# Completion counts published by the activation engine for output-projection and feed-forward accumulator tiles that bypass the small buffer

A Trainium2 kernel in raw Bass, reviewed for correctness before it was run.

## The reference

~~~python
import jax, jax.numpy as jnp
from jax import lax
import numpy as np
import math
D_MODEL = 2048
BATCH = 1
SEQ = 256
DEPTH = 1
GLA_HEADS = 4
GLA_KEY_DIM = D_MODEL // 2
GLA_VALUE_DIM = D_MODEL
GLA_HEAD_K = GLA_KEY_DIM // GLA_HEADS
GLA_HEAD_V = GLA_VALUE_DIM // GLA_HEADS
GK_RANK = 16
GATE_LOGIT_NORMALIZER = 16.0
CHUNK = 64
CONV_WIDTH = D_MODEL
CONV_K = 3
FFN_HIDDEN = ((8 * D_MODEL + 3 * 256 - 1) // (3 * 256)) * 256
EPS = 1e-6
IN_SPLITS = [
    GLA_KEY_DIM,
    GLA_KEY_DIM,
    GLA_VALUE_DIM,
    GLA_VALUE_DIM,
    GK_RANK,
    CONV_WIDTH,
    CONV_WIDTH,
    CONV_WIDTH,
    D_MODEL,
    D_MODEL,
]
IN_COLS = int(sum(IN_SPLITS))
SPLIT_IDX = [int(i) for i in np.cumsum(IN_SPLITS)[:-1]]
def rmsnorm(x, w):
    xf = x.astype(jnp.float32)
    y = xf * lax.rsqrt(jnp.mean(xf * xf, axis=-1, keepdims=True) + EPS)
    return (y * w.astype(jnp.float32)).astype(x.dtype)
def gla_chunked(q, k, v, log_g):
    b_, s, h, dk = q.shape
    dv = v.shape[-1]
    n = s // CHUNK
    f32 = jnp.float32
    def chunks(t):
        return t.astype(f32).reshape(b_, n, CHUNK, h, t.shape[-1]).transpose(1, 0, 3, 2, 4)
    qc = chunks(q) * (dk ** -0.5)
    kc = chunks(k)
    vc = chunks(v)
    gc = chunks(log_g)
    bcum = jnp.cumsum(gc, axis=3)
    b_last = bcum[..., -1:, :]
    q_dec = qc * jnp.exp(bcum)
    k_dec = kc * jnp.exp(-bcum)
    k_to_end = kc * jnp.exp(b_last - bcum)
    causal = jnp.tril(jnp.ones((CHUNK, CHUNK), dtype=bool))
    scores = jnp.einsum('nbhik,nbhjk->nbhij', q_dec, k_dec)
    scores = jnp.where(causal, scores, 0.0)
    o_intra = jnp.einsum('nbhij,nbhjv->nbhiv', scores, vc)
    def step(state, inp):
        q_d, k_e, v_n, decay = inp
        o_inter = jnp.einsum('bhik,bhkv->bhiv', q_d, state)
        state = state * decay[:, :, 0, :, None] + jnp.einsum('bhjk,bhjv->bhkv', k_e, v_n)
        return state, o_inter
    state0 = jnp.zeros((b_, h, dk, dv), f32)
    _, o_inter = lax.scan(step, state0, (q_dec, k_to_end, vc, jnp.exp(b_last)))
    o = o_intra + o_inter
    return o.transpose(1, 0, 3, 2, 4).reshape(b_, s, h, dv)
def causal_depthwise_conv(u, w):
    s = u.shape[1]
    up = jnp.pad(u, ((0, 0), (CONV_K - 1, 0), (0, 0)))
    return sum(up[:, j:j + s, :] * w[j] for j in range(CONV_K))
def hybrid_mixer(h, w_in, w_gk_up, b_gk_up, gla_norm_w, conv_w, w_out):
    b_, s, _ = h.shape
    proj = jnp.einsum('bsd,de->bse', h, w_in)
    (q, k, v, g_out, gk_low, gate_b, gate_c, xc, merge_a, merge_b) = jnp.split(proj, SPLIT_IDX, axis=-1)
    gk = jnp.einsum('bsr,rk->bsk', gk_low, w_gk_up) + b_gk_up
    log_g = jax.nn.log_sigmoid(gk.astype(jnp.float32)) / GATE_LOGIT_NORMALIZER
    o = gla_chunked(q.reshape(b_, s, GLA_HEADS, GLA_HEAD_K),
                    k.reshape(b_, s, GLA_HEADS, GLA_HEAD_K),
                    v.reshape(b_, s, GLA_HEADS, GLA_HEAD_V),
                    log_g.reshape(b_, s, GLA_HEADS, GLA_HEAD_K))
    o = rmsnorm(o, gla_norm_w).astype(h.dtype)
    y_a = (o * jax.nn.silu(g_out.reshape(b_, s, GLA_HEADS, GLA_HEAD_V))).reshape(b_, s, GLA_VALUE_DIM)
    y_b = gate_b * causal_depthwise_conv(gate_c * xc, conv_w)
    merged = jax.nn.sigmoid(merge_a) * y_a + jax.nn.sigmoid(merge_b) * y_b
    return jnp.einsum('bse,ed->bsd', merged, w_out)
def swiglu(h, w_gate_up, w_down):
    gu = jnp.einsum('bsd,df->bsf', h, w_gate_up)
    gate, up = jnp.split(gu, [FFN_HIDDEN], axis=-1)
    return jnp.einsum('bsf,fd->bsd', jax.nn.silu(gate) * up, w_down)
def first_inputs(seed: int = 0) -> dict:
    key = jax.random.key(seed)
    ks = jax.random.split(key, 12)
    f32 = jnp.float32
    nrm = lambda k, shape, scale: jax.random.normal(k, shape, f32) * scale
    return {
        "x": nrm(ks[0], (BATCH, SEQ, D_MODEL), 1.0),
        "mix_norm_w": 1.0 + nrm(ks[1], (DEPTH, D_MODEL), 0.02),
        "w_in": nrm(ks[2], (DEPTH, D_MODEL, IN_COLS), D_MODEL ** -0.5),
        "w_gk_up": nrm(ks[3], (DEPTH, GK_RANK, GLA_KEY_DIM), GK_RANK ** -0.5),
        "b_gk_up": nrm(ks[4], (DEPTH, GLA_KEY_DIM), 0.1),
        "gla_norm_w": 1.0 + nrm(ks[5], (DEPTH, GLA_HEAD_V), 0.02),
        "conv_w": nrm(ks[6], (DEPTH, CONV_K, CONV_WIDTH), CONV_K ** -0.5),
        "w_out": nrm(ks[7], (DEPTH, D_MODEL, D_MODEL), D_MODEL ** -0.5),
        "ffn_norm_w": 1.0 + nrm(ks[8], (DEPTH, D_MODEL), 0.02),
        "w_gate_up": nrm(ks[9], (DEPTH, D_MODEL, 2 * FFN_HIDDEN), D_MODEL ** -0.5),
        "w_down": nrm(ks[10], (DEPTH, FFN_HIDDEN, D_MODEL), FFN_HIDDEN ** -0.5),
        "final_norm_w": 1.0 + nrm(ks[11], (D_MODEL,), 0.02),
    }
def first_block(x, mix_norm_w, w_in, w_gk_up, b_gk_up, gla_norm_w, conv_w, w_out,
              ffn_norm_w, w_gate_up, w_down, final_norm_w):
    h = x
    for l in range(DEPTH):
        h = h + hybrid_mixer(rmsnorm(h, mix_norm_w[l]), w_in[l], w_gk_up[l], b_gk_up[l],
                             gla_norm_w[l], conv_w[l], w_out[l])
        h = h + swiglu(rmsnorm(h, ffn_norm_w[l]), w_gate_up[l], w_down[l])
    return rmsnorm(h, final_norm_w)
HYENA_WIDTH = 1024
CONV_WIDTH_2 = 3
FILTER_EMB_DIM = 33
FILTER_HIDDEN = 64
DECAY_TARGET = 1e-2
FAST_DECAY_PCT = 0.3
SLOW_DECAY_PCT = 1.5
DECAY_SHIFT = 0.05
N_HEADS = 8
QK_NOPE_DIM = 128
QK_ROPE_DIM = 64
V_HEAD_DIM = 128
Q_LORA_RANK = 512
KV_LORA_RANK = 256
ROPE_THETA = 10000.0
Q_BLOCK = 128
ATTN_WIDTH = N_HEADS * V_HEAD_DIM
MIX_WIDTH = HYENA_WIDTH + ATTN_WIDTH
IN_PROJ_WIDTH = 3 * HYENA_WIDTH + Q_LORA_RANK + KV_LORA_RANK + QK_ROPE_DIM
D_FF = 5632
NORM_EPS = 1e-6
def _rmsnorm(x, gain):
    xf = x.astype(jnp.float32)
    y = xf * lax.rsqrt(jnp.mean(xf * xf, axis=-1, keepdims=True) + NORM_EPS)
    return (y * gain.astype(jnp.float32)).astype(x.dtype)
def _dwconv_centred(x, w, b):
    k = w.shape[0]
    half = k // 2
    s = x.shape[1]
    xp = jnp.pad(x, ((0, 0), (half, half), (0, 0)))
    return sum(xp[:, j:j + s] * w[j] for j in range(k)) + b
def _position_features(L):
    t = jnp.linspace(0.0, 1.0, L, dtype=jnp.float32)[:, None]
    bands = (FILTER_EMB_DIM - 1) // 2
    w = 2.0 * math.pi * jnp.arange(L, dtype=jnp.float32) / L
    f = jnp.linspace(1e-4, bands - 1, bands, dtype=jnp.float32)
    ang = w[:, None] * f[None, :]
    return t, jnp.concatenate([t, jnp.cos(ang), -jnp.sin(ang)], axis=-1)
def _implicit_filters(t, z, w1, b1, fr1, w2, b2, fr2, w3):
    f32 = jnp.float32
    L = t.shape[0]
    h = jnp.sin(fr1.astype(f32) * (z @ w1.astype(f32) + b1.astype(f32)))
    h = jnp.sin(fr2.astype(f32) * (h @ w2.astype(f32) + b2.astype(f32)))
    h = h @ w3.astype(f32)
    max_decay = math.log(DECAY_TARGET) / FAST_DECAY_PCT
    min_decay = math.log(DECAY_TARGET) / SLOW_DECAY_PCT
    deltas = jnp.abs(jnp.linspace(min_decay, max_decay, HYENA_WIDTH, dtype=f32))
    window = jnp.exp(-t * deltas[None, :]) + DECAY_SHIFT
    h = h.reshape(L, 2, HYENA_WIDTH) * window[:, None, :]
    h_fwd, h_bwd = h[:, 0], h[:, 1]
    return jnp.concatenate([h_fwd, jnp.zeros((1, HYENA_WIDTH), f32), h_bwd[1:][::-1]], axis=0)
def _bidir_long_conv(u, k2, bias):
    L = u.shape[1]
    n = 2 * L
    uf = jnp.fft.rfft(u.astype(jnp.float32), n=n, axis=1)
    kf = jnp.fft.rfft(k2, n=n, axis=0)
    y = jnp.fft.irfft(uf * kf[None], n=n, axis=1)[:, :L]
    return (y + u.astype(jnp.float32) * bias.astype(jnp.float32)).astype(u.dtype)
def _rope(x, cos, sin):
    x1, x2 = jnp.split(x, 2, axis=-1)
    return x * cos + jnp.concatenate([-x2, x1], axis=-1) * sin
def _mla(c_q, c_kv, k_pe, q_norm_gain, w_uq, kv_norm_gain, w_ukv, cos, sin):
    B, S, _ = c_q.shape
    dqk = QK_NOPE_DIM + QK_ROPE_DIM
    q = (_rmsnorm(c_q, q_norm_gain) @ w_uq).reshape(B, S, N_HEADS, dqk)
    q_nope, q_pe = q[..., :QK_NOPE_DIM], q[..., QK_NOPE_DIM:]
    kv = (_rmsnorm(c_kv, kv_norm_gain) @ w_ukv).reshape(B, S, N_HEADS, QK_NOPE_DIM + V_HEAD_DIM)
    k_nope, v = kv[..., :QK_NOPE_DIM], kv[..., QK_NOPE_DIM:]
    q_pe = _rope(q_pe, cos[:, None, :], sin[:, None, :])
    k_pe = _rope(k_pe, cos, sin)
    q = jnp.concatenate([q_nope, q_pe], axis=-1)
    k = jnp.concatenate([k_nope, jnp.broadcast_to(k_pe[:, :, None, :], (B, S, N_HEADS, QK_ROPE_DIM))], axis=-1)
    scale = dqk ** -0.5
    nb = S // Q_BLOCK
    qb = q.reshape(B, nb, Q_BLOCK, N_HEADS, dqk).transpose(1, 0, 2, 3, 4)
    def attend(q_blk):
        s = jnp.einsum('bqhd,bkhd->bhqk', q_blk, k).astype(jnp.float32) * scale
        p = jax.nn.softmax(s, axis=-1).astype(v.dtype)
        return jnp.einsum('bhqk,bkhd->bqhd', p, v)
    o = lax.map(attend, qb)
    return o.transpose(1, 0, 2, 3, 4).reshape(B, S, ATTN_WIDTH)
def second_inputs(seed: int = 0) -> dict:
    key = jax.random.key(seed)
    ks = jax.random.split(key, 32)
    f32 = jnp.float32
    def nrm(k, shape, scale):
        return jax.random.normal(k, shape, f32) * scale
    def gain(k, n):
        return 1.0 + 0.05 * jax.random.normal(k, (DEPTH, n), f32)
    return {
        "x": nrm(ks[0], (BATCH, SEQ, D_MODEL), 1.0),
        "pre_mix_gain": gain(ks[1], D_MODEL),
        "w_in": nrm(ks[2], (DEPTH, D_MODEL, IN_PROJ_WIDTH), D_MODEL ** -0.5),
        "hyena_conv_w": nrm(ks[3], (DEPTH, CONV_WIDTH_2, 3 * HYENA_WIDTH), CONV_WIDTH_2 ** -0.5),
        "hyena_conv_b": nrm(ks[4], (DEPTH, 3 * HYENA_WIDTH), 0.02),
        "filt_w1": nrm(ks[5], (DEPTH, FILTER_EMB_DIM, FILTER_HIDDEN), FILTER_EMB_DIM ** -0.5),
        "filt_b1": nrm(ks[6], (DEPTH, FILTER_HIDDEN), 0.02),
        "filt_freq1": 1.0 + 0.1 * jax.random.normal(ks[7], (DEPTH, FILTER_HIDDEN), f32),
        "filt_w2": nrm(ks[8], (DEPTH, FILTER_HIDDEN, FILTER_HIDDEN), FILTER_HIDDEN ** -0.5),
        "filt_b2": nrm(ks[9], (DEPTH, FILTER_HIDDEN), 0.02),
        "filt_freq2": 1.0 + 0.1 * jax.random.normal(ks[10], (DEPTH, FILTER_HIDDEN), f32),
        "filt_w3": nrm(ks[11], (DEPTH, FILTER_HIDDEN, 2 * HYENA_WIDTH), FILTER_HIDDEN ** -0.5),
        "hyena_bias": nrm(ks[12], (DEPTH, HYENA_WIDTH), 0.5),
        "q_norm_gain": gain(ks[13], Q_LORA_RANK),
        "w_uq": nrm(ks[14], (DEPTH, Q_LORA_RANK, N_HEADS * (QK_NOPE_DIM + QK_ROPE_DIM)), Q_LORA_RANK ** -0.5),
        "kv_norm_gain": gain(ks[15], KV_LORA_RANK),
        "w_ukv": nrm(ks[16], (DEPTH, KV_LORA_RANK, N_HEADS * (QK_NOPE_DIM + V_HEAD_DIM)), KV_LORA_RANK ** -0.5),
        "hyena_out_gain": gain(ks[17], HYENA_WIDTH),
        "attn_out_gain": gain(ks[18], ATTN_WIDTH),
        "w_out": nrm(ks[19], (DEPTH, MIX_WIDTH, D_MODEL), MIX_WIDTH ** -0.5),
        "post_mix_gain": gain(ks[20], D_MODEL),
        "pre_ffn_gain": gain(ks[21], D_MODEL),
        "w_up": nrm(ks[22], (DEPTH, D_MODEL, 2 * D_FF), D_MODEL ** -0.5),
        "ffn_conv_w": nrm(ks[23], (DEPTH, CONV_WIDTH_2, D_FF), CONV_WIDTH_2 ** -0.5),
        "ffn_conv_b": nrm(ks[24], (DEPTH, D_FF), 0.02),
        "w_down": nrm(ks[25], (DEPTH, D_FF, D_MODEL), D_FF ** -0.5),
        "post_ffn_gain": gain(ks[26], D_MODEL),
    }
def second_block(x, pre_mix_gain, w_in, hyena_conv_w, hyena_conv_b, filt_w1, filt_b1, filt_freq1,
              filt_w2, filt_b2, filt_freq2, filt_w3, hyena_bias, q_norm_gain, w_uq, kv_norm_gain,
              w_ukv, hyena_out_gain, attn_out_gain, w_out, post_mix_gain, pre_ffn_gain, w_up,
              ffn_conv_w, ffn_conv_b, w_down, post_ffn_gain):
    B, S, _ = x.shape
    pos = jnp.arange(S, dtype=jnp.float32)
    inv_freq = 1.0 / (ROPE_THETA ** (jnp.arange(0, QK_ROPE_DIM, 2, dtype=jnp.float32) / QK_ROPE_DIM))
    ang = pos[:, None] * inv_freq[None, :]
    ang = jnp.concatenate([ang, ang], axis=-1)
    cos = jnp.cos(ang).astype(x.dtype)
    sin = jnp.sin(ang).astype(x.dtype)
    t, z = _position_features(S)
    h = x
    for l in range(DEPTH):
        xn = _rmsnorm(h, pre_mix_gain[l])
        proj = xn @ w_in[l]
        o1 = 3 * HYENA_WIDTH
        o2 = o1 + Q_LORA_RANK
        o3 = o2 + KV_LORA_RANK
        xh, c_q, c_kv, k_pe = proj[..., :o1], proj[..., o1:o2], proj[..., o2:o3], proj[..., o3:]
        xh = _dwconv_centred(xh, hyena_conv_w[l], hyena_conv_b[l])
        x0 = xh[..., :HYENA_WIDTH]
        x1 = xh[..., HYENA_WIDTH:2 * HYENA_WIDTH]
        v = xh[..., 2 * HYENA_WIDTH:]
        k2 = _implicit_filters(t, z, filt_w1[l], filt_b1[l], filt_freq1[l], filt_w2[l], filt_b2[l],
                               filt_freq2[l], filt_w3[l])
        y_hyena = x0 * _bidir_long_conv(x1 * v, k2, hyena_bias[l])
        y_attn = _mla(c_q, c_kv, k_pe, q_norm_gain[l], w_uq[l], kv_norm_gain[l], w_ukv[l], cos, sin)
        mixed = jnp.concatenate([_rmsnorm(y_hyena, hyena_out_gain[l]),
                                 _rmsnorm(y_attn, attn_out_gain[l])], axis=-1) @ w_out[l]
        h = h + _rmsnorm(mixed, post_mix_gain[l])
        hn = _rmsnorm(h, pre_ffn_gain[l])
        gu = hn @ w_up[l]
        g = _dwconv_centred(gu[..., :D_FF], ffn_conv_w[l], ffn_conv_b[l])
        u = gu[..., D_FF:]
        f = (jax.nn.gelu(g, approximate=True) * u) @ w_down[l]
        h = h + _rmsnorm(f, post_ffn_gain[l])
    return h
def setup_inputs(seed=0):
    out = dict(first_inputs(seed))
    for name, value in second_inputs(seed + 1).items():
        if name != "x":
            out[name + "_2"] = value
    return out
def reference(
    x, mix_norm_w, w_in, w_gk_up, b_gk_up, gla_norm_w, conv_w, w_out, ffn_norm_w, w_gate_up,
    w_down, final_norm_w, pre_mix_gain_2, w_in_2, hyena_conv_w_2, hyena_conv_b_2, filt_w1_2,
    filt_b1_2, filt_freq1_2, filt_w2_2, filt_b2_2, filt_freq2_2, filt_w3_2, hyena_bias_2,
    q_norm_gain_2, w_uq_2, kv_norm_gain_2, w_ukv_2, hyena_out_gain_2, attn_out_gain_2, w_out_2,
    post_mix_gain_2, pre_ffn_gain_2, w_up_2, ffn_conv_w_2, ffn_conv_b_2, w_down_2,
    post_ffn_gain_2,
):
    x = first_block(
        x, mix_norm_w, w_in, w_gk_up, b_gk_up, gla_norm_w, conv_w, w_out, ffn_norm_w, w_gate_up,
        w_down, final_norm_w,
    )
    return second_block(
        x, pre_mix_gain_2, w_in_2, hyena_conv_w_2, hyena_conv_b_2, filt_w1_2, filt_b1_2,
        filt_freq1_2, filt_w2_2, filt_b2_2, filt_freq2_2, filt_w3_2, hyena_bias_2,
        q_norm_gain_2, w_uq_2, kv_norm_gain_2, w_ukv_2, hyena_out_gain_2, attn_out_gain_2,
        w_out_2, post_mix_gain_2, pre_ffn_gain_2, w_up_2, ffn_conv_w_2, ffn_conv_b_2, w_down_2,
        post_ffn_gain_2,
    )
_drawn_inputs = setup_inputs
def setup_inputs(seed=0):
    import zlib
    import numpy as np
    out = dict(_drawn_inputs(seed))
    spreads = {}
    factors = {'b_gk_up': 2.764,
     'gla_norm_w': 5.776,
     'ffn_norm_w': 2.753,
     'hyena_conv_b_2': 2.846,
     'filt_b1_2': 3.19,
     'filt_b2_2': 2.746,
     'ffn_conv_b_2': 4.978}
    for name, (base, spread) in spreads.items():
        noise = np.random.default_rng([zlib.crc32(name.encode()), seed]).standard_normal(out[name].shape)
        drawn = base * np.exp(spread * noise) if base else spread * noise
        out[name] = __import__('jax').numpy.asarray(drawn.astype(out[name].dtype))
    for name, factor in factors.items():
        out[name] = (out[name] * factor).astype(out[name].dtype)
    return out
~~~

## The kernel before

This version deadlocked:

~~~text
DeadlockException: Deadlock detected!
simulate(): machine quiescent with 6 timeline(s) still parked — deadlock:
  core 0 I-12180: parked on SemWait { wait: SyncWait { sync_type: semaphore, id: 115, ant_name: Some("acc_free"), wait_mode: sem_ge_reg, wait_value: None, wait_reg: Some("PE_tmp_12176") }, receive_overhead_ns: 12 }
  core 0 I-13721: parked on SemWait { wait: SyncWait { sync_type: semaphore, id: 96, ant_name: Some("barrier_Pool_Activation_PE_DVE_SP_gather"), wait_mode: sem_ge_imm, wait_value: Some(4), wait_reg: None }, receive_overhead_ns: 8 }
  core 0 I-13759: parked on SemWait { wait: SyncWait { sync_type: semaphore, id: 111, ant_name: Some("lo_made"), wait_mode: sem_ge_reg, wait_value: None, wait_reg: Some("SP_tmp_653") }, receive_overhead_ns: 0 }
  core 0 I-2960: parked on SemWait { wait: SyncWait { sync_type: semaphore, id: 119, ant_name: Some("gate_in"), wait_mode: sem_ge_imm, wait_value: Some(79), wait_reg: None }, receive_overhead_ns: 8 }
  core 0 I-2963: parked on DeviceAcquire { device: Engine { engine: Activation, component: WAIT_STAGE }, role: OTHER, parts: DeviceParts { mask: 65535, mode: 0 } }
  core 0 I-6551: parked on SemWait { wait: SyncWait { sync_type: semaphore, id: 114, ant_name: Some("small_made"), wait_mode: sem_ge_imm, wait_value: Some(331), wait_reg: None }, receive_overhead_ns: 11 }
  Core 0: DVE waits for ACT, ACT waits for DVE.
  The program has branches, so an instruction said to be still to come may never run.
[cut]
~~~

Parts that the change does not touch are left out, as marked.

~~~python
from contextlib import ExitStack, contextmanager
import numpy as np
import concourse.bass as bass
from concourse import mybir
F32 = mybir.dt.float32
F32R = mybir.dt.float32r
ALU = mybir.AluOpType
ACT = mybir.ActivationFunctionType
AX = mybir.AxisListType
P = 128
D = 2048
S = 256
DT = D // P
EPS = 1e-6
FF = 5632
FT = FF // P
GROUPS = 2
GT = FT // GROUPS
KD = GT // 2
RAW = 4
SPLIT = 2
HEADS = 4
DK = 256
DV = 512
CH = 64
NCH = S // CH
RANK = 16
VEC = {}
# ... lines 29 to 38 left out
NVEC = _at
U_QKV, N_QKV = 0, 33
U_CONV, N_CONV = 33, 64
U_OUT, N_OUT = 97, 32
U_WO = 129
U_FF1 = 145
FF_UNITS = 2 * GT + 2 * DT
U_V = 17
T_V = 17
T_CONV = T_V + 2 * HEADS
T_OUT = T_CONV + N_CONV
T_WO = T_OUT + N_OUT
T_FF1 = T_WO + DT
FF_TILES = 2 * GT + DT
# ... lines 53 to 68 left out
def k_blocks(u, run=0):
# ... lines 70 to 78 left out
    inside = u - U_FF1
    return KD if 0 <= inside < GROUPS * FF_UNITS and inside % FF_UNITS >= 2 * GT else DT
ROUNDER = 1.5 * 2.0 ** 23
TURN = (6.28125, float(np.float32(2 * np.pi - 6.28125)))
PI_BELOW = 3.1415925
GATE_NORM = 16.0
POOL_WO = 1 + 2 * DT
POOL_FF1 = POOL_WO + 2 + 4 * DT
HY = 1024
HT = HY // P
LQ, LKV = 512, 256
QT, KVT = LQ // P, LKV // P
NH = 8
ROPE = 64
QK_SCALE = (P + ROPE) ** -0.5
EMB, FILT = 33, 64
U_LAT = U_FF1 + GROUPS * FF_UNITS
U_HY = U_LAT + QT + KVT + 1
N_HY = 4
U_UQ = U_HY + N_HY
U_UK = U_UQ + 3
U_UV = U_UK + 2
# ... lines 101 to 103 left out
COLS = 4
DOWN = 6
FF2_UNITS = 2 * GT + COLS * DOWN
FF2_TILES = 2 * GT + 2 * COLS
N_UNITS = U_FF2 + GROUPS * FF2_UNITS
T_LAT = T_FF1 + GROUPS * FF_TILES
T_HY = T_LAT + QT + KVT + 1
T_UQ = T_HY + N_HY
T_UK = T_UQ + 12
T_UV = T_UK + 8
# ... lines 114 to 116 left out
V_LAT = 3 * DT + FT
V_MIX = V_LAT + DT
V_FF2 = V_MIX
G_FF2 = 2 * DT + 2 + FT
def build_program(nc, d, out):
    ctx = ExitStack()
    with ctx:
# ... lines 124 to 126 left out
        KB = 1024
# ... lines 128 to 141 left out
        A = misc + 12 * KB
# ... lines 143 to 183 left out
        B = A + 74 * KB + 512
# ... lines 185 to 190 left out
        XA = 80 * KB
# ... lines 192 to 232 left out
        USED_TOP = A + 83 * KB + 292
        assert base + USED_TOP <= nc.sbuf_usable_end, (base + USED_TOP, nc.sbuf_usable_end)
        acc = ctx.enter_context(nc.psum_tensor("acc", [P, 4, 512], F32))
        aux = ctx.enter_context(nc.psum_tensor("aux", [P, 4, 512], F32))
        def sem(name):
            return ctx.enter_context(nc.semaphore(name))
# ... lines 239 to 245 left out
        lo_used = sem("lo_used")
        small_made = sem("small_made")
        acc_free = sem("acc_free")
        op_f32 = sem("op_f32")
# ... lines 250 to 360 left out
        LATENTS = ((0, QT), (QT, QT + KVT))
# ... lines 362 to 377 left out
        def _(sp):
# ... lines 379 to 396 left out
            load(U_WO, d["w_out"], 16, 2048)
            for g in range(GROUPS):
                load(U_FF1 + g * FF_UNITS, d["w_gate_up"][g], 2 * GT, 2048)
                load(U_FF1 + g * FF_UNITS + 2 * GT, d["w_down"][g], 2 * DT, KD * P)
# ... lines 401 to 433 left out
            load(U_FF2 + 4, d["w_up"][0][4:], 2 * GT - 4, 2048)
            for g in range(GROUPS):
                u0 = U_FF2 + g * FF2_UNITS
                if g:
# ... lines 438 to 450 left out
        def _(act):
# ... lines 452 to 457 left out
            def settle():
                act.sem_inc(act_settled, 1)
            def split(u, run=0):
                if k_blocks(u, run) is None:
# ... lines 462 to 469 left out
            def mixed(t, run, done, n=1):
# ... lines 471 to 473 left out
                if n == 1:
                    act.activation(small[:, b % 2], acc[:, b, S:2 * S], ACT.Copy).then_inc(small_made, 1)
                else:
                    act.activation(small[:], acc[:, b:b + 2, S:2 * S], ACT.Copy).then_inc(small_made, 2)
            def prepare(function):
                step.wait()
# ... lines 480 to 517 left out
            with act.Fori(0, HEADS // 2) as i:
                for g in range(2):
# ... lines 520 to 524 left out
                    for c in range(2):
                        act.activation(v_tok[:, bass.ds(2 * i + g, 1), c], acc[:, bank(T_V + 2 * g + c)], ACT.Copy,
                                       scale=rstd_t[:, c:c + 1]).then_inc(small_made, 1)
            def head_part(hd, slot):
                if slot == 3:
# ... lines 530 to 559 left out
                for p in range(2):
                    u = U_OUT + 2 * p
                    split(u + 2, 4 * i)
                    split(u + 3, 4 * i)
                    mixed(T_OUT + 2 * p, 4 * i, 4 * i + (u + 2), 2)
                    act.wait_ge(gate_in, 2 * i + (DT + 3 + p))
                    act.activation(tmp[:, 2:4], tmp[:, 0:2], ACT.Sigmoid).then_inc(gate_out, 1)
                    act.wait_ge(op_f32, 2 * i + (DT + 1 + p))
                    settle()
                    act.activation(xb[:, bass.ds(2 * i + p, 1), 0:S], yb[:, bass.ds(2 * i + p, 1)], ACT.Copy).then_inc(op_hi, 1)
            with act.Fori(0, DT // 4) as i:
                for j in range(4):
                    u = U_WO + j
                    split(u + 2, 4 * i)
                    mixed(T_WO + j, 4 * i, 4 * i + (u + 1))
                    act.wait_ge(op_f32, 4 * i + (2 * DT + 1 + j))
                    settle()
                    act.activation(xa[:, bass.ds(4 * i + j, 1), 0:S], tmp[:, 2], ACT.Copy).then_inc(op_hi, 1)
            for g in range(GROUPS):
                u0, t0 = U_FF1 + g * FF_UNITS, T_FF1 + g * FF_TILES
                v0, g0 = 3 * DT + g * GT, 2 * DT + 2 + g * GT
                def gated(run, pairs, ahead=0):
                    for p in range(2):
                        u, t = u0 + 2 * p, t0 + 2 * p
                        if p or ahead < 1:
                            split(u + 2, run)
                        if p or ahead < 2:
                            split(u + 3, run)
                        mixed(t, run, run + (u + 2), 2)
                        act.wait_ge(gate_in, pairs + (g0 + 1 + p))
                        act.activation(tmp[:, 2], tmp[:, 0], ACT.Silu).then_inc(gate_out, 1)
                        act.wait_ge(op_f32, pairs + (v0 + 1 + p))
                        settle()
                        act.activation(hid[:, bass.ds(pairs + p, 1), 0:S], tmp[:, 3], ACT.Copy).then_inc(op_hi, 1)
                if g == 0:
                    split(u0 + 2)
                    root(HEADS + 2)
                if g == 0:
                    gated(0, 0, ahead=1)
                with act.Fori(1 - g, GT // 2 - 1) as i:
                    gated(4 * i, 2 * i)
                gated(2 * GT - 4, GT - 2)
                u1, t1 = u0 + 2 * GT, t0 + 2 * GT
                def down(run, tiles):
                    for j in range(4):
                        split(u1 + 2 * j + 2, run)
                        split(u1 + 2 * j + 3, run)
                        mixed(t1 + j, tiles, run + (u1 + 2 * j + 2))
                        if g == GROUPS - 1:
                            act.wait_ge(op_f32, tiles + (3 * DT + FT + 1 + j))
                            settle()
                            act.activation(xa[:, bass.ds(tiles + j, 1), 0:S], tmp[:, 2], ACT.Copy).then_inc(op_hi, 1)
                with act.Fori(0, DT // 4 - 1) as i:
                    down(8 * i, 4 * i)
                down(2 * DT - 8, DT - 4)
            split(U_LAT + 2)
            root(HEADS + 3)
            split(U_LAT + 3)
            root(HEADS + 4)
            def h_evicted(g, b):
                act.wait_ge(h_turned, g + 1)
                if g == 0:
                    act.wait_ge(h_read, 1)
                for c in range(2):
                    last = act.activation(h_tok[:, g, c], aux[:, b + c], ACT.Copy, scale=r_h[:, c:c + 1])
                last.then_inc(h_read, 1)
            for j in range(U_HY - U_LAT):
                if j >= 2:
                    split(U_LAT + j + 2)
                mixed(T_LAT + j, 0, U_LAT + j + 1)
                if j == 4:
                    act.wait_ge(row_turned, 1)
                    act.activation(r_h[:], aux[:, 3, 0:S:P], ACT.Copy).then_inc(h_read, 1)
                if j in (4, 6):
                    h_evicted((j - 4) // 2, j - 4)
                if j:
                    act.wait_ge(lat_f32, j)
                    act.activation(mix_sq[:, j - 1], lat[:, j - 1], ACT.Square).then_inc(lat_squared, 1)
            def stage_heads(i):
                act.activation(qh[:], q_n[:, 2 * i:2 * i + 2], ACT.Copy).then_inc(head_q, 1)
                act.activation(kh[:], k_n[:, 2 * i:2 * i + 2], ACT.Copy).then_inc(head_q, 1)
            def mixer_part(s):
                if s == 0:
                    act.wait_ge(var_made, HEADS + 6)
                    act.activation(lat_r[:], lat_r[:], ACT.Sqrt).then_inc(std_made, 2)
                if s == 2:
                    for n, (a, b) in enumerate(LATENTS):
                        act.wait_ge(lat_norm, n + 1)
                        act.activation((cq_s if n == 0 else ckv_s)[:, :, 0:S], lat[:, a:b], ACT.Copy).then_inc(lat_hi, 1)
                if s == 4:
                    act.wait_ge(acc_free, T_UV + 4)
                    stage_heads(0)
                if 5 <= s < 13:
                    i = (s - 5) // 2
                    for e in range(2):
                        if s % 2:
                            act.wait_ge(attn_peak, 2 * i + (e + 1))
                            for c in range(2):
                                act.activation(prob[:, e, c], aux[:, e, c * S:(c + 1) * S], ACT.Exp, bias=peak[:, e, c:c + 1],
                                               scale=QK_SCALE, accum_out=rows[:, e, c:c + 1]).then_inc(attn_exp, 1)
                        else:
                            act.wait_ge(attn_turned, 2 * i + (e + 1))
                            act.activation(prob_t[:, e], aux[:, 2 - 2 * e], ACT.Copy).then_inc(attn_probt, 1)
                    if s % 2 == 0 and i < NH // 2 - 1:
                        act.wait_ge(attn_scores, 2 * i + 2)
                        stage_heads(i + 1)
                if s in (9, 11):
                    act.wait_ge(filt_arg, (s - 7) // 2)
                    act.activation(f_h[:], f_arg[:], ACT.Sin).then_inc(filt_sin, 1)
                if s in (16, 17):
                    for n in (2 * (s - 16), 2 * (s - 16) + 1):
                        act.wait_ge(k_spec_made, n + 1)
                        act.activation(spec[:, :, n // 2, n % 2 * 512:n % 2 * 512 + 512], aux[:, n % 2 * 2:n % 2 * 2 + 2],
                                       ACT.Copy).then_inc(k_copied, 1)
                if s == 18:
                    for c in range(2):
                        act.wait_ge(u_turned, c + 1)
                        act.activation(u_tok[:, c], aux[:, 2 * c:2 * c + 2], ACT.Copy).then_inc(u_copied, 1)
                if s in (1, 3):
                    h_evicted(2 + s // 2, 2)
                if s == 21:
                    act.wait_ge(spec_ready, 4)
                    act.activation(sq_attn[:], q_n[:], ACT.Square, scale=HY ** -0.5).then_inc(attn_squared, 1)
                if s == 22:
                    for k in range(HT):
                        act.activation(x_attn[:, k, 0:S], q_n[:, k], ACT.Copy, scale=column("attn_out_gain", k)).then_inc(attn_hi, 1)
            for n in range(3 * HT):
                u, t, _ = hyena_unit(n)
                mixer_part(n)
                split(u + 2)
                mixed(t, 0, u + 1)
                if n == N_HY - 1:
                    t = T_UQ
                    for u in range(U_UQ, U_UV):
                        split(u + 2)
                        for c in range(4):
                            if c < 3:
                                act.wait_ge(quarter_made, 3 * (u - U_UQ) + c + 1)
                            mixed(t, 0, u + 1 if c == 3 else u)
                            t += 1
                    for u in range(U_UV, U_HY2):
                        split(u + 2)
                        for c in range(2):
                            act.wait_ge(lo_used, u + 1)
                            act.activation(v2[:, c, (u - U_UV) * 512:(u - U_UV + 1) * 512], acc[:, bank(t)], ACT.Copy)\
                               .then_inc(small_made, 2 if t == T_HY2 - 2 else 1)
                            t += 1
            def hyena_high(a, b):
                for k in range(a, b):
                    act.activation(x_hyena[:, k, 0:S], xh[:, 2 * HT + k], ACT.Copy, scale=column("hyena_out_gain", k)).then_inc(hyena_hi, 1)
            def attn_branch(q):
                t = T_WO2 + 2 * q
                act.wait_ge(lo_used, U_WO2 + 2 * q + 2)
                act.wait_ge(attn_rstd, 1)
                for c in range(2):
                    act.activation(branch[:, q, c], acc[:, bank(t + c)], ACT.Copy, scale=r_attn[:, c:c + 1]).then_inc(acc_free, 1)
            def mix_square(q, c):
                act.wait_ge(acc_free, T_WO2 + 2 * q + c + 5)
                if q > COLS or c:
                    act.wait_ge(mix_squared, 2 * (q - COLS) + c)
                act.activation(squares[:], branch[:, q - COLS, c], ACT.Square, scale=D ** -0.5,
                               accum_out=s_mix[:, c, q - COLS:q - COLS + 1]).then_inc(mix_squared, 1)
            def root_of(made_, number, into, mean, done):
                act.wait_ge(made_, number)
                act.activation(into, mean, ACT.Sqrt, bias=column("eps", 0)).then_inc(done, 1)
            prepare(ACT.Sqrt)
            split(U_WO2 + 2)
            act.wait_ge(conv_done, 2)
            act.activation(sq_hyena[:], xh[:, 2 * HT:3 * HT], ACT.Square, scale=HY ** -0.5).then_inc(hyena_squared, 1)
            hyena_high(0, 4)
            split(U_WO2 + 3)
            hyena_high(4, HT)
            root_of(attn_sum, 1, r_attn[:], aux[:, 0, 0:2], attn_root)
            attn_branch(0)
            for q in range(1, COLS):
                split(U_WO2 + 2 * q + 2)
                split(U_WO2 + 2 * q + 3)
                if q == 2:
                    root_of(hyena_sum, 1, r_hyena[:], aux[:, 0, 2:4], hyena_root)
                attn_branch(q)
            for q in range(COLS, 2 * COLS - 2):
                split(U_WO2 + 2 * q + 2)
                split(U_WO2 + 2 * q + 3)
                mix_square(q, 0)
                mix_square(q, 1)
            split(U_WO2 + 14)
            split(U_FF2)
            split(U_FF2 + 1)
            split(U_WO2 + 15)
            mix_square(6, 0)
            mix_square(6, 1)
            mix_square(7, 0)
            def z_high(i):
                c, g = i // COLS, i % COLS
                act.wait_ge(z_turned, i + 1)
                for k in range(4):
                    last = act.activation(xa[:, 4 * g + k, c * P:(c + 1) * P], aux[:, i % 4, k * P:(k + 1) * P], ACT.Copy,
                                          scale=column("pre_ffn_gain", 4 * g + k))
                last.then_inc(z_hi, 1)
            root_of(mix_mean, 1, r_mix[:, 0:1], r_mix[:, 0:1], mix_root)
            z_high(0)
            z_high(1)
            mix_square(7, 1)
            root_of(mix_mean, 2, r_mix[:, 1:2], r_mix[:, 1:2], mix_root)
            for i in range(2, 6):
                z_high(i)
            split(U_FF2 + 2)
            z_high(6)
            z_high(7)
            for i in range(2 * COLS):
                c, g = i // COLS, i % COLS
                if i:
                    act.wait_ge(z_squared, i)
                act.activation(squares[:], h_tok[:, g, c], ACT.Square, scale=D ** -0.5, accum_out=s_ff[:, c, g:g + 1]).then_inc(z_squared, 1)
            root_of(ff_mean, 1, r_ff[:], r_ff[:], ff_root)
            split(U_FF2 + 3)
            prepare(ACT.Gelu_apprx_tanh)
            for g in range(GROUPS):
                u0, t0 = U_FF2 + g * FF2_UNITS, T_FF2 + g * FF2_TILES
                v0, g0 = V_FF2 + g * GT, G_FF2 + g * GT
                def gated(run, pairs, ahead=1, last=False):
                    for p in range(2):
                        u, t = u0 + 2 * p, t0 + 2 * p
                        if p or ahead < 2:
                            split(u + 3, run)
                        mixed(t, run, run + (u + 2), 2)
                        act.wait_ge(gate_in, pairs + (g0 + 1 + p))
                        act.activation(tmp[:, 2], tmp[:, 2], ACT.Gelu_apprx_tanh).then_inc(gate_out, 1)
                        if not (last and p):
                            split(u + 4, run)
                        act.wait_ge(op_f32, pairs + (v0 + 1 + p))
                        settle()
                        act.activation(hid[:, bass.ds(pairs + p, 1), 0:S], tmp[:, 3], ACT.Copy).then_inc(op_hi, 1)
                if g == 0:
                    gated(0, 0, ahead=2)
                else:
                    split(u0 + 2)
                with act.Fori(1 - g, GT // 2 - 1) as i:
                    gated(4 * i, 2 * i)
                gated(2 * GT - 4, GT - 2, last=True)
                u1, t1 = u0 + 2 * GT, t0 + 2 * GT
                def out_square(c, k):
                    act.wait_ge(out_added, 2 * c + k + 1)
                    if c or k:
                        act.wait_ge(out_squared, 2 * c + k)
                    act.activation(squares[:], ff_out[:, c, k], ACT.Square, scale=D ** -0.5,
                                   accum_out=s_out[:, k, c:c + 1]).then_inc(out_squared, 1)
                if g == GROUPS - 1:
                    prepare(ACT.Sqrt)
                for c in range(COLS):
                    for j in range(DOWN):
                        split(u1 + DOWN * c + j + 2)
                    for k in range(2):
                        if g == 0:
                            if k == 0:
                                act.wait_ge(lo_used, u1 + DOWN * (c + 1))
                            act.activation(ff_out[:, c, k], acc[:, bank(t1 + 2 * c + k)], ACT.Copy).then_inc(acc_free, 1)
                        else:
                            out_square(c, k)
                            if c == COLS - 1:
                                root_of(out_mean, k + 1, r_out[:, k:k + 1], r_out[:, k:k + 1], out_root)
        @block.gpsimd
        def _(pool):
            def fold(tiles, made, number, order):
                into = tiles[:, 4 * order[0]:4 * order[0] + 4]
                for n, g in enumerate(order[1:]):
                    pool.wait_ge(made, n + 2)
                    if n:
                        pool.wait_ge(folded, number + n)
                    pool.tensor_tensor(into, into, tiles[:, 4 * g:4 * g + 4], ALU.add).then_inc(folded, 1)
            fold(sq_all, sums_made, 0, (0, 1, 2, 3))
            pool.memset(ssum[:], 0.0).then_inc(pool_step, 1)
            with pool.Fori(0, DT) as i:
                pool.wait_ge(h_new, i + 1)
                pool.wait_ge(pool_step, 2 * i + 1)
                pool.tensor_tensor(sq[:], h[:, bass.ds(i, 1)], h[:, bass.ds(i, 1)], ALU.mult).then_inc(pool_step, 1)
                pool.wait_ge(pool_step, 2 * i + 2)
                pool.tensor_tensor(ssum[:], ssum[:], sq[:], ALU.add).then_inc(pool_step, 1)
            pool.wait_ge(sums_done, 2)
            pool.memset(ssum[:], 0.0).then_inc(pool_step, 1)
            pool.memset(ssum2[:], 0.0).then_inc(pool_step, 1)
            with pool.Fori(0, DT) as i:
                for k, (total, tile) in enumerate(((ssum, tmp[:, 3]), (ssum2, h[:, bass.ds(i, 1)]))):
                    pool.wait_ge(h_new, 2 * i + (2 * DT + 1 + k))
                    pool.wait_ge(pool_step, 4 * i + (POOL_WO + 2 + 2 * k))
                    pool.tensor_tensor(sq[:], tile, tile, ALU.mult).then_inc(pool_step, 1)
                    pool.wait_ge(pool_step, 4 * i + (POOL_WO + 3 + 2 * k))
                    pool.tensor_tensor(total[:], total[:], sq[:], ALU.add).then_inc(pool_step, 1)
        @block.vector
        def _(dve):
            step = Steps(dve, dve_step)
            def split(u, run=0):
                if k_blocks(u, run) is None:
                    return
                kt = k_blocks(u, run)
                dve.wait_ge(hi_made, made(u, run))
                if u >= SPLIT:
                    dve.wait_ge(lo_used, consumed(u, run))
                dve.tensor_tensor(lo_part(u, run)[:, 0:kt * P], raw[:, u % RAW, 0:kt * P],
                                  hi_part(u, run)[:, 0:kt * P], ALU.subtract).then_inc(lo_made, 1)
            def total(t, run, n=1):
                b = bank(t)
                if step.n:
                    step.wait()
                dve.wait_ge(small_made, run + (t + n))
                if n == 1:
                    dve.tensor_tensor(tmp[:, b % 2], acc[:, b, 0:S], small[:, b % 2], ALU.add).then_inc(acc_free, 1)
                else:
                    dve.tensor_tensor(tmp[:, 0:2], acc[:, b:b + 2, 0:S], small[:], ALU.add).then_inc(acc_free, 2)
                dve.wait_ge(acc_free, run + (t + n + 4))
            rstd2 = rstd[:].rearrange("p (a s) -> p a s", a=1).broadcast_to([P, 2, S])
            def scaled_pair():
                step(dve.tensor_tensor(tmp[:, 0:2], tmp[:, 0:2], rstd2, ALU.mult))
                step.wait()
            def norm(sums, number, source, width):
                dve.wait_ge(sums_done, sums)
                dve.tensor_scalar(scale2[:], source, 1.0 / width, EPS, ALU.mult, ALU.add).then_inc(var_made, 1)
                dve.wait_ge(std_made, number)
            dve.engine_nop().then_inc(acc_free, 4)
            dve.wait_ge(vec_loaded, 16)
            def gained(g):
                dve.wait_ge(x_loaded[g], 16)
                for m in range(4 * g, 4 * g + 4):
                    dve.tensor_scalar(xf[:, m], h[:, m], column("mix_norm_w", m), None, ALU.mult).then_inc(op_f32, 1)
            gained(0)
            for g in range(4):
                if g < 3:
                    gained(g + 1)
                dve.wait_ge(op_hi, 4 * g + 4)
                dve.tensor_tensor(xa[:, 4 * g:4 * g + 4, S:2 * S], xf[:, 4 * g:4 * g + 4],
                                  xa[:, 4 * g:4 * g + 4, 0:S], ALU.subtract).then_inc(op_lo, 4)
                if g in (0, 3):
                    split(g // 3)
            split(2)
            norm(1, 1, aux[:, 0, 0:S], D)
            step(dve.reciprocal(rstd[:], scale2[:]))
            total(0, 0)
            step.wait()
            step(dve.tensor_tensor(gkl[:], tmp[0:RANK, bank(0) % 2], rstd[0:RANK], ALU.mult))
            def gates(piece):
                if piece == 2:
                    for t in range(8):
                        if t % 2 == 0:
                            dve.wait_ge(gk_made, t // 2 + 1)
                        last = dve.tensor_scalar(e_nb[:, t], aux[:, t // 2, t % 2 * S:(t % 2 + 1) * S],
                                                 column("b_gk_up", t), None, ALU.add)
                        if t == 7:
                            last.then_inc(gate_in, 1)
                        else:
                            step(last)
                if piece == 6:
                    dve.wait_ge(gate_in, 1)
                    step.wait()
                    dve.wait_ge(gate_out, 1)
                    step(dve.scalar_tensor_tensor(e_end[:], e_nb[:], 0.0, e_b[:], ALU.min, ALU.subtract))
                if piece in (7, 8):
                    dve.wait_ge(consts_loaded, 5 * 16)
                    step.wait()
                    for t in range(4 * (piece - 7), 4 * (piece - 6)):
                        step(dve.tensor_tensor_scan(e_nb[:, t], reset[:], e_end[:, t], 0.0, ALU.mult, ALU.add))
                if piece == 9:
                    step.wait()
                    chunks = e_nb[:].rearrange("p t (n c) -> p (t n) c", c=CH)
                    ends = chunks[:, :, CH - 1:CH].broadcast_to([P, 8 * NCH, CH])
                    dve.tensor_tensor(e_end[:].rearrange("p t (n c) -> p (t n) c", c=CH), ends, chunks, ALU.subtract).then_inc(gate_in, 1)
                if piece == 14:
                    dve.wait_ge(gate_out, 2)
                    step.wait()
                    stage(0)
            def stage(hd):
                two, q, k = bass.ds(hd * 2, 2), bass.ds(hd * 4, 2), bass.ds(hd * 4 + 2, 2)
                k, end, start = (x.rearrange("p t (n c) -> p t n c", c=CH) for x in (qkv[:, k], e_end[:, two], e_nb[:, two]))
                step(dve.tensor_copy(dec[:], e_b[:, two, CH - 1:S:CH]))
                step(dve.tensor_tensor(k_mix[:, :, 0:NCH:2], k[:, :, 0:NCH:2], end[:, :, 0:NCH:2], ALU.mult))
                step(dve.tensor_tensor(k_own[:], k, start, ALU.mult))
                step(dve.scalar_tensor_tensor(q_s[:], qkv[:, q], DK ** -0.5, e_b[:, two], ALU.mult, ALU.mult))
                step(dve.tensor_tensor(k_far[:, :, CH:P], k[:, :, 1], end[:, :, 1], ALU.mult))
                step.wait()
                step(dve.tensor_tensor(k_far[:, :, 0:CH], k_mix[:, :, 0], dec[:, :, 1:2].broadcast_to([P, 2, CH]), ALU.mult))
                step(dve.tensor_copy(k_mix[:, :, 1:NCH:2], k_own[:, :, 1:NCH:2]))
                step(dve.tensor_copy(q_far[:, :, 0:CH], q_s[:, :, 2 * CH:3 * CH]))
                step(dve.tensor_tensor(q_far[:, :, CH:P], q_s[:, :, 3 * CH:S], dec[:, :, 2:3].broadcast_to([P, 2, CH]), ALU.mult))
                step.wait()
                dve.sem_inc(staged, 1)
            def q_k(j):
                total(j, 0)
                step.wait()
                step(dve.tensor_tensor(qkv[:, j - 1], tmp[:, bank(j) % 2], rstd[:], ALU.mult))
                split(j + 2)
            for j in range(1, 17):
                q_k(j)
                if j == 1:
                    step.wait()
                    dve.engine_nop().then_inc(gkl_made, 1)
                gates(j)
            with dve.Fori(0, HEADS // 2) as i:
                for g in range(2):
                    for m in range(4):
                        if m == 3:
                            dve.wait_ge(small_made, 4 * i + (T_V + 2 * g + 2))
                            dve.sem_inc(acc_free, 2)
                        split(U_V + 4 * g + m + 2, 8 * i)
            def head_part(hd, slot, last):
                if slot == 1:
                    dve.wait_ge(scores_made, hd + 1)
                    dve.tensor_tensor(sc[:], aux[:, 2, 0:3 * P], mask_s[:], ALU.mult).then_inc(masked, 1)
                if slot == 3 and not last:
                    stage(hd + 1)
                if slot == 4:
                    dve.wait_ge(o_squared, 2 * hd + 2)
                    dve.tensor_scalar(o_var[:], o_sum[:], 1.0 / DV, EPS, ALU.mult, ALU.add).then_inc(var_made, 1)
                if slot == 5:
                    dve.wait_ge(std_made, hd + 2)
# ... lines 973 to 1024 left out
            with step.loop(DT // 4, 0) as i:
                for j in range(4):
# ... lines 1027 to 1033 left out
                    split(u + 2, 4 * i)
            for g in range(GROUPS):
                u0, t0 = U_FF1 + g * FF_UNITS, T_FF1 + g * FF_TILES
                v0, g0 = 3 * DT + g * GT, 2 * DT + 2 + g * GT
# ... lines 1038 to 1061 left out
                def down(run, tiles):
                    for j in range(4):
                        t, m = t1 + j, bass.ds(tiles + j, 1)
                        split(u1 + 2 * j + 2, run)
                        total(t, tiles)
                        if g < GROUPS - 1:
                            dve.tensor_tensor(h[:, m], h[:, m], tmp[:, bank(t) % 2], ALU.add).then_inc(h_new, 1)
                        else:
# ... lines 1070 to 1105 left out
            def latent_projections():
                t = T_UQ
                for u in range(U_UQ, U_UV):
                    for c in range(4):
                        n = t - T_UQ
                        dst = q_n[:, n] if n < 8 else q_p[:, n - 8] if n < 12 else k_n[:, n - 12]
                        dve.wait_ge(small_made, t + 1)
                        dve.tensor_tensor(dst, acc[:, bank(t), 0:S], small[:, bank(t) % 2], ALU.add).then_inc(acc_free, 1)
                        t += 1
                    split(u + 2)
                for u in range(U_UV, U_HY2):
                    split(u + 2)
                dve.wait_ge(small_made, T_HY2)
                dve.engine_nop().then_inc(acc_free, T_HY2 - T_UV)
            def rotary():
# ... lines 1121 to 1393 left out
            step.wait()
            for g in range(GROUPS):
                u0, t0 = U_FF2 + g * FF2_UNITS, T_FF2 + g * FF2_TILES
                v0, g0 = V_FF2 + g * GT, G_FF2 + g * GT
# ... lines 1398 to 1443 left out
                for c in range(COLS):
# ... lines 1445 to 1448 left out
                    if g and c < COLS - 1:
                        for k in range(2):
                            out_sum(c, k)
                        dve.sem_inc(acc_free, 2)
            out_sum(COLS - 1, 0)
            out_rstd(0)
# ... lines 1455 to 1465 left out
        def _(pe):
# ... lines 1467 to 1523 left out
            SINGLES = ((0, 12), (12, 14), (14, 15), (15, 16))
            def settle():
                pe.sem_inc(pe_settled, 1)
            def late(v0):
                return {0: v0 + 12, 12: v0 + 13, 13: v0 + 14, 14: v0 + 15, 15: v0 + 16}
# ... lines 1529 to 1617 left out
            with pe.Fori(1, DT // 4) as i:
                for j in range(4):
                    unit(U_WO + j, 4 * i, T_WO + j, 4 * i, xb)
            for g in range(GROUPS):
                u0, t0 = U_FF1 + g * FF_UNITS, T_FF1 + g * FF_TILES
                if g == 0:
# ... lines 1624 to 1870 left out
            for i in range(2 * COLS):
                if i < 2 * COLS - 2:
                    turn_z(i + 2)
                first_part(i)
            for g in range(GROUPS):
                u0, t0 = U_FF2 + g * FF2_UNITS, T_FF2 + g * FF2_TILES
                if g == 0:
# ... lines 1878 to 1888 left out
                for c in range(COLS):
                    t = t1 + 2 * c
                    pe.wait_ge(acc_free, t + 2)
                    staggered = g == GROUPS - 1 and c == COLS - 1
                    for n in range(DOWN - 2 if staggered else DOWN):
                        k0 = 4 * n
# ... lines 1895 to 1903 left out
def _layout(i):
# ... lines 1905 to 1911 left out
    def halves(w):
        w = w.reshape(GROUPS, 2, KD, P, DT, P).transpose(0, 4, 1, 3, 2, 5)
        return f(w).reshape(GROUPS, 2 * DT, P, KD * P)
    def paired(w):
        w = blocks(w)
        return f(np.stack([w[:FT], w[FT:]], 1)).reshape(GROUPS, 2 * GT, P, D)
    w = i["w_in"][0]
    ends = np.cumsum([0, 1024, 1024, D, D, RANK, D, D, D, D, D])
# ... lines 1920 to 1935 left out
    ang = np.tile(ang, (1, 4)).T
# ... lines 1937 to 1962 left out
    w_out2 = w_out2.reshape(2, 2, 4, P, COLS, 512).transpose(0, 4, 1, 3, 2, 5).reshape(DT, P, 2048)
    down2 = np.zeros((GROUPS, COLS, DOWN * 4, 512, P), f32).transpose(0, 1, 2, 4, 3)
    down2[:, :, 0:GT] = i["w_down_2"][0].reshape(GROUPS, GT, P, COLS, 512).transpose(0, 3, 1, 2, 4)
    down2 = f(down2.reshape(GROUPS, COLS * DOWN, 4, P, 512).transpose(0, 1, 3, 2, 4)).reshape(GROUPS, COLS * DOWN, P, 2048)
    reset = np.ones((P, S), f32)
    reset[:, ::CH] = 0
# ... lines 1969 to 1987 left out
def kernel(**inputs):
# ... lines 1989 to 1992 left out
    for name, a in _layout({n: np.asarray(v) for n, v in inputs.items()}).items():
        a = np.ascontiguousarray(a)
        arrays[f"in_{name}"] = a
        aps[name] = nc.dram_tensor(f"in_{name}", a.shape, mybir.dt.from_np(a.dtype), kind="ExternalInput").ap()
    out = nc.dram_tensor("out", (2, P, D), F32, kind="ExternalOutput").ap()
# ... lines 1998 to 2001 left out
~~~

## The change

Accumulator tiles carry one running number, and the vector engine waits for `small_made` to reach that number before it adds the two halves of a tile. The tiles of the second block's output projection and of its down projection are taken straight from PSUM, so nothing advances `small_made` for them. The change has the activation engine add the missing counts in bulk, `4 * COLS` before the output projection and `2 * COLS` before the first group's down projection. The absolute waits of the later gated tiles then line up again.

~~~diff
--- before.py
+++ after.py
@@ -721,8 +721,9 @@
                                accum_out=s_mix[:, c, q - COLS:q - COLS + 1]).then_inc(mix_squared, 1)
             def root_of(made_, number, into, mean, done):
                 act.wait_ge(made_, number)
                 act.activation(into, mean, ACT.Sqrt, bias=column("eps", 0)).then_inc(done, 1)
+            act.sem_inc(small_made, 4 * COLS)
             prepare(ACT.Sqrt)
             split(U_WO2 + 2)
             act.wait_ge(conv_done, 2)
             act.activation(sq_hyena[:], xh[:, 2 * HT:3 * HT], ACT.Square, scale=HY ** -0.5).then_inc(hyena_squared, 1)
@@ -803,9 +804,11 @@
                     if c or k:
                         act.wait_ge(out_squared, 2 * c + k)
                     act.activation(squares[:], ff_out[:, c, k], ACT.Square, scale=D ** -0.5,
                                    accum_out=s_out[:, k, c:c + 1]).then_inc(out_squared, 1)
-                if g == GROUPS - 1:
+                if g == 0:
+                    act.sem_inc(small_made, 2 * COLS)
+                else:
                     prepare(ACT.Sqrt)
                 for c in range(COLS):
                     for j in range(DOWN):
                         split(u1 + DOWN * c + j + 2)
~~~

## The check

The check is the build for the chip, then a run in the instruction-level simulator with its race detector on. The run must end, and the outputs must be finite and agree with the reference within bounds. The ways it can end:

A. it passes
B. a data race: two accesses to the same memory (SBUF, PSUM or DRAM) that nothing orders, a PSUM bank conflict among them
C. a semaphore race: a wait that different increments can meet, or an increment or clear that is not ordered with a wait and can change what the wait sees
D. deadlock or hang: instructions wait on each other for ever, whether the build finds the cycle, the simulator stops, or the run times out
E. NaN or inf turns up in an output or on the way
F. wrong values: finite, but they differ from the reference by more than the check allows
G. a read of memory that was never written or still holds another tile's data, or an access out of bounds
H. the build refuses the kernel: no space, an operand or instruction that the hardware rules do not allow, or a check of the builder such as low-precision accumulation
I. the chip stops the program with an error

## The review, before the run

**Why the old version stopped.** The vector engine was parked on `small_made` at 331, and the activation engine on `gate_in` at 79. G_FF2 = 2·16+2+44 = 78, so 79 is the first gated pair of the second feed-forward.

The tile numbers are T_V 17, T_CONV 25, T_OUT 89, T_WO 121, T_FF1 137, T_LAT 257, T_HY 264, T_UQ 268 and T_UV 288. T_HY2 is in an omitted line. The increment `2 if t == T_HY2 - 2 else 1` and the nop adding `T_HY2 - T_UV` both fit T_HY2 = 293, one number being skipped. Twenty hyena tiles then give T_WO2 = 313, and sixteen more give T_FF2 = 329. The first pair waits for 329+2 = 331, exactly as reported. The old count was 313+2 = 315.

**Counts after the change.**
- Entry: 313 + 16 + 2 = 331. Correct.
- End of group 0's gated tiles: 329 + 44 = 373.
- Group 1: t0 = 329 + 52 = 381, first wait 383. The count is 373 + 8 + 2 = 383. Correct.
- Group 1's down tiles have no later `total`, so no third bulk count is needed.

The reported cycle is therefore broken by value.

**Ordering of the second bulk increment.** Before it, the last `gated` call executes `act.wait_ge(op_f32, ...)` and then `settle()`, itself a `sem_inc`. The vector engine signals that `op_f32` value only after it has consumed the final pair, so every earlier `small_made` wait and increment is finished. Safe.

**Ordering of the first bulk increment.** This is the place that deserves the least trust. Only function definitions separate `act.sem_inc(small_made, 4 * COLS)` from the last trip of the hyena loop. That trip ends in `mixed(t, 0, u + 1)` for tile 312. The `mixed` call issues `act.activation(small[:, b % 2], ...).then_inc(small_made, 1)`, an engine instruction whose count arrives on completion.

The Trainium skill's PSUM page says semaphore operations run on the sequencer, which waits only for earlier engine instructions to be dispatched. No wait in the code holds the bulk count behind the activation.

Suppose the semaphore is at 312 and tile 312's activation is in flight. The bulk count takes it to 328. The vector engine's wait for tile 312, `small_made` ≥ 313, is then met without that activation. If tile 311 is also pending, 311 + 16 meets both waits. The vector engine may then read `small[:, b % 2]` before or while the activation engine writes it. Two different increments can meet one wait, and the data behind it is unprotected.

Elsewhere the code guards this case:
- `step.wait()` precedes `dve.sem_inc(staged, 1)`.
- `total` ends in `dve.wait_ge(acc_free, run + (t + n + 4))` after its own increment.
- `dve.engine_nop().then_inc(acc_free, T_HY2 - T_UV)` puts a bulk count in engine order.

The first bulk increment has none of these. `act.wait_ge(conv_done, 2)`, which could plausibly have ordered it, comes after it, as does `prepare(ACT.Sqrt)` with its own `step.wait()`.

**Other points.**
- `acc_free`: unchanged. `attn_branch`, the group 0 evictions and the vector engine's `dve.sem_inc(acc_free, 2)` help keep it at tile + 4.
- Buffers, PSUM banks, shapes, dtypes, SBUF space: unchanged. A 16 or 8 step on a compute semaphore resembles the existing step of 4 on `acc_free`.
- Numerics: no arithmetic changed. The gated part of the second feed-forward had not run past its first pair, so a later fault could still be hidden there.

The early count could show up as a semaphore race or as a data race on `small`. The wait is satisfied before the read takes place, so the semaphore report is more likely to come first. The change passes only if the detector credits the bulk count with the earlier activation's completion, or the vector engine always arrives late.

A 0.17, B 0.18, C 0.48, D 0.07, E 0.02, F 0.04, G 0.02, H 0.01, I 0.01

Forecast: C

## The result

The version failed with a semaphore race.

~~~text
SemaphoreRace: Activation (I-2768) increments semaphore 114:small_made from 313 to 329 and is not ordered after DVE (I-6308)'s wait for it >= 312, which can be met by Activation (I-2760) (incremented it to 312) and also by this update: on hardware the wait may pass after either.
~~~

## The repair

A later version passed the same check. Against the failing version:

~~~diff
--- before.py
+++ after.py
@@ -716,28 +716,28 @@
             def mix_square(q, c):
                 act.wait_ge(acc_free, T_WO2 + 2 * q + c + 5)
                 if q > COLS or c:
                     act.wait_ge(mix_squared, 2 * (q - COLS) + c)
                 act.activation(squares[:], branch[:, q - COLS, c], ACT.Square, scale=D ** -0.5,
                                accum_out=s_mix[:, c, q - COLS:q - COLS + 1]).then_inc(mix_squared, 1)
             def root_of(made_, number, into, mean, done):
                 act.wait_ge(made_, number)
                 act.activation(into, mean, ACT.Sqrt, bias=column("eps", 0)).then_inc(done, 1)
-            act.sem_inc(small_made, 4 * COLS)
             prepare(ACT.Sqrt)
             split(U_WO2 + 2)
             act.wait_ge(conv_done, 2)
             act.activation(sq_hyena[:], xh[:, 2 * HT:3 * HT], ACT.Square, scale=HY ** -0.5).then_inc(hyena_squared, 1)
             hyena_high(0, 4)
             split(U_WO2 + 3)
             hyena_high(4, HT)
             root_of(attn_sum, 1, r_attn[:], aux[:, 0, 0:2], attn_root)
             attn_branch(0)
+            act.sem_inc(small_made, 4 * COLS)
             for q in range(1, COLS):
                 split(U_WO2 + 2 * q + 2)
                 split(U_WO2 + 2 * q + 3)
                 if q == 2:
                     root_of(hyena_sum, 1, r_hyena[:], aux[:, 0, 2:4], hyena_root)
                 attn_branch(q)
             for q in range(COLS, 2 * COLS - 2):
                 split(U_WO2 + 2 * q + 2)
                 split(U_WO2 + 2 * q + 3)
@@ -799,30 +799,30 @@
                     gated(4 * i, 2 * i)
                 gated(2 * GT - 4, GT - 2, last=True)
                 u1, t1 = u0 + 2 * GT, t0 + 2 * GT
                 def out_square(c, k):
                     act.wait_ge(out_added, 2 * c + k + 1)
                     if c or k:
                         act.wait_ge(out_squared, 2 * c + k)
                     act.activation(squares[:], ff_out[:, c, k], ACT.Square, scale=D ** -0.5,
                                    accum_out=s_out[:, k, c:c + 1]).then_inc(out_squared, 1)
-                if g == 0:
-                    act.sem_inc(small_made, 2 * COLS)
-                else:
+                if g:
                     prepare(ACT.Sqrt)
                 for c in range(COLS):
                     for j in range(DOWN):
                         split(u1 + DOWN * c + j + 2)
                     for k in range(2):
                         if g == 0:
                             if k == 0:
                                 act.wait_ge(lo_used, u1 + DOWN * (c + 1))
                             act.activation(ff_out[:, c, k], acc[:, bank(t1 + 2 * c + k)], ACT.Copy).then_inc(acc_free, 1)
+                            if c == k == 1:
+                                act.sem_inc(small_made, 2 * COLS)
                         else:
                             out_square(c, k)
                             if c == COLS - 1:
                                 root_of(out_mean, k + 1, r_out[:, k:k + 1], r_out[:, k:k + 1], out_root)
         @block.gpsimd
         def _(pool):
             def fold(tiles, made, number, order):
                 into = tiles[:, 4 * order[0]:4 * order[0] + 4]
                 for n, g in enumerate(order[1:]):
~~~

## Which parts matter

Each of these was run through the same check:

- only the part of the repair at lines 725 to 725 (from `act.sem_inc(small_made, 4 * COLS)`) of the failing version: deadlocked ("DeadlockException: Deadlock detected! / simulate(): machine quiescent with 6 timeline(s) still parked — deadlock: /   core 0 I-12181: parked on SemWait { wait: SyncWait { sync_type: semaphore, id: 115, ant_name: Some("acc_free"), wait_mode: sem_ge_reg, wait_value: None, wait_reg: Some("PE_tmp_12177") }, receive_overhead_ns: 12 }")
- the repair without its part at lines 735 to 735 (from `for q in range(1, COLS):`) of the failing version: deadlocked ("DeadlockException: Deadlock detected! / simulate(): machine quiescent with 6 timeline(s) still parked — deadlock: /   core 0 I-12181: parked on SemWait { wait: SyncWait { sync_type: semaphore, id: 115, ant_name: Some("acc_free"), wait_mode: sem_ge_reg, wait_value: None, wait_reg: Some("PE_tmp_12177") }, receive_overhead_ns: 12 }")
- the repair without its part at lines 808 to 810 (from `if g == 0:`) of the failing version: failed with a data race ("PsumBankConflict: PSUM bank conflict (core 0): DVE READ(acc) and the earlier PE WRITE(acc) both use PSUM bank 1, partitions 0-31, and nothing orders them: the earlier instruction is PE instruction #12665 and engine DVE is only synchronized with PE instructions through #12650. Two engines may not access one 2048-byte PSUM bank within the same 32-partition quadrant at the same time, reads included and whether or not their bytes overlap (here partitions 0-127 on PE and 0-127 on DVE): the bank is one single-ported RAM per partition and the hardware does not ")
- the repair without its part at lines 820 to 820 (from `else:`) of the failing version: deadlocked ("DeadlockException: Deadlock detected! / simulate(): machine quiescent with 38 timeline(s) still parked — deadlock: /   core 0 I-13084: parked on DeviceAcquire { device: Engine { engine: PE, component: WAIT_STAGE }, role: OTHER, parts: DeviceParts { mask: 65535, mode: 0 } }")
- only the part of the repair at lines 735 to 735 (from `for q in range(1, COLS):`) of the failing version: failed with a semaphore race, as before
- only the part of the repair at lines 808 to 810 (from `if g == 0:`) of the failing version: failed with a semaphore race, as before

## Why

**The fault.** The cause is one line of the change, `act.sem_inc(small_made, 4 * COLS)`, placed directly after the hyena loop on the activation engine. It adds 16, which is the step in the message: 313 to 329.

The loop `for n in range(3 * HT)` has 24 trips. If `hyena_unit` (omitted) numbers tiles in order, and T_HY2 is 293 as the review inferred, trips 4 to 23 make tiles 293 to 312. Each `mixed` ends in `.then_inc(small_made, 1)`, so the loop ends at 313. A vector-engine wait of the form shown in `total`, `dve.wait_ge(small_made, run + (t + n))`, asks for 312 at tile 311, the trip before last.

Nothing printed between the last `mixed` and the bulk increment makes the activation engine wait for the vector engine. `small` has two slots (`small[:, b % 2]`), so reusing one needs only the tile two back, 310, to have been consumed; the waits inside `mixed` are omitted. The vector engine may therefore still stand before its wait for 312. That wait can then be met by the real increment to 312 (I-2760) or by the jump to 329 (I-2768), which is what the tool says. The wait for 313 looks equally exposed, but the message does not name it.

**What removes it.** The repair deletes the line (725) and issues the same 16 after `attn_branch(0)` (735). By then the activation engine has passed `act.wait_ge(conv_done, 2)`, the wait in `root_of(attn_sum, ...)`, the `lo_used` wait in `attn_branch(0)`, and `act.wait_ge(attn_rstd, 1)`. The code that posts these is mostly omitted. For `attn_rstd` the vector engine is the likely poster, since the gpsimd program printed above has no such line. Its program order would then put its hyena waits first. Which of these waits supplies the order is not settled. The move is a cure: no older wait is left for the bulk count to meet, and the next one, 331, needs the first pair's own 2 on top of 329.

**The runs.**
- 735 alone keeps the old line and still gives the semaphore race, which fits a fault in the old place.
- 725 alone, and the repair without 735, both deadlock. The count is 16 short, as in the version before. There, in code order, activation issues `mixed` for the first pair and then waits for `gate_in` 79. The vector engine stands earlier in that pair, at `small_made` 331, with only 313 + 2 = 315 available. Activation waits for the vector engine to get past that point, and the vector engine waits for counts that no one posts. The excerpts of the part runs show only the tensor engine's parked wait, so that they repeat this cycle is inferred.

**The second increment.** The repair also moves the 8 counts into the down loop (808 to 810 and 820). The repair without 808 to 810 adds them twice. After group 0 the count would be 373 + 16 = 389, so group 1's first wait, 383, is met before its data exist. That fits the bank conflict reported between the tensor engine's write and the vector engine's read, though the message names no tile. The repair without 820 never adds them, and it deadlocks. 808 to 810 alone still meets the first race.

These runs show that neither no addition nor two additions of 8 will do, as the arithmetic says. They do not show that its old place was wrong: there, by its numbering, `act.wait_ge(op_f32, ...)` already follows the vector engine's last wait of group 0, though the vector code that posts that count is omitted. Moving only the first increment (725 with 735) was not run.

## On a chip

It could do harm on a chip. The Trainium skill's PSUM page says semaphore operations run on the sequencer, which waits only for earlier engine instructions to be dispatched, so the 16 could land while the last copy into `small` is in flight and let the vector engine read it too early, or read the same PSUM bank while activation reads it. Whether the timing ever lines up is not shown; in the simulated run the semaphore already stood at 313 when the bulk count arrived.

## The review in hindsight

The review was right, and it named both the line and the letter. The deciding step was to ask what holds the bulk count behind the last tile's activation, and to notice that `act.wait_ge(conv_done, 2)` and `prepare(ACT.Sqrt)` both come after it. It also covered the wait that the tool reported, with "If tile 311 is also pending, 311 + 16 meets both waits".

One real flaw is the closing condition, which names as one way to pass that "the vector engine always arrives late". A late wait is just as unordered, and either increment could still meet it. The tool objected with the semaphore already at 313, so no early pass was needed. The fault is that the bulk increment is ordered neither behind the vector engine's waits nor behind the completion of the activations whose increments those waits count.

Its finding that the second bulk increment was "Safe" is not contradicted. The repair moved that one too, but no run isolates the move.

## What to carry to other kernels

When one engine advances a shared running count in bulk, check the values and then check separately that every earlier wait on that semaphore has been passed before the bulk increment issues, or that the bulk increment is ordered behind the increments that those waits count. Correct totals do not help if a slower consumer still has a lower wait ahead of it and nothing orders the bulk increment behind the increments that this wait counts. Look for a wait, ahead of the bulk increment, on something the consumer posts once it is past its last lower wait, and check as well that the bulk step cannot meet a later wait before that wait's data exist. When moving such an increment, remove the old one: here a missing count deadlocked, and the 8 counts added in both places ended in a PSUM bank conflict.
